# A change to a kernel

A Trainium2 kernel in raw Bass. Each change is traced through the code before it is run; then its result is given, and at the end why.

## The inputs

From the reference program:

~~~python
D_MODEL = 1024
BATCH = 1
SEQ = 256
DEPTH = 1
DEC_BATCH = 8
DEC_SEQ = 4
PAST_LEN = 2048
PAGE_SIZE = 128
H_A = 4
DK_A = 128
DV_A = 128
D_A = H_A * DK_A
DV_TOT_A = H_A * DV_A
HGRN_CHUNK = 64
H_B = 8
HD_B = 64
D_B = H_B * HD_B
LORA_W = 64
LORA_A = 64
LORA_G = 128
RW_START = 2 * D_A + 2 * DV_TOT_A
RW_COLS = 3 * D_B + LORA_W + LORA_A + LORA_G
GATE_START = RW_START + RW_COLS
D_IN = GATE_START + 2 * D_MODEL
N_EXPERTS = 32
TOP_K = 4
D_FF = 1024
SWIGLU_LIMIT = 7.0
SWIGLU_ALPHA = 1.702
MOE_BLOCK = 128
EPS = 1e-6
RWKV_GN_EPS = 64e-5
kernel_name = "hgrn2_rwkv7_gated_moe_decode_step"
_drawn_inputs = setup_inputs
def setup_inputs(seed: int = 0) -> dict:
    key = jax.random.key(seed)
    ks = jax.random.split(key, 32)
    def nrm(k, shape, scale):
        return jax.random.normal(k, shape, jnp.float32) * scale
    return {
        "x_prompt": nrm(ks[0], (BATCH, SEQ, D_MODEL), 1.0),
        "x_sample": nrm(ks[1], (DEC_BATCH, DEC_SEQ, D_MODEL), 1.0),
        "state_hgrn": nrm(ks[2], (DEPTH, DEC_BATCH, H_A, DK_A, DV_A), 0.5),
        "state_rwkv": nrm(ks[3], (DEPTH, DEC_BATCH, H_B, HD_B, HD_B), 0.3),
        "state_shift": nrm(ks[4], (DEPTH, DEC_BATCH, D_MODEL), 1.0),
        "norm1_w": 1.0 + nrm(ks[5], (DEPTH, D_MODEL), 0.02),
        "w_in": nrm(ks[6], (DEPTH, D_MODEL, D_IN), D_MODEL ** -0.5),
        "hgrn_lb_logits": nrm(ks[7], (DEPTH + 1, D_A), 0.5),
        "hgrn_gnorm_w": 1.0 + nrm(ks[8], (DEPTH, DV_A), 0.02),
        "rwkv_mu": jax.random.uniform(ks[9], (DEPTH, RW_COLS), jnp.float32),
        "rwkv_w0": nrm(ks[10], (DEPTH, D_B), 0.5),
        "rwkv_w2": nrm(ks[11], (DEPTH, LORA_W, D_B), 0.5 * LORA_W ** -0.5),
        "rwkv_a0": nrm(ks[12], (DEPTH, D_B), 0.1),
        "rwkv_a2": nrm(ks[13], (DEPTH, LORA_A, D_B), 0.5 * LORA_A ** -0.5),
        "rwkv_g2": nrm(ks[14], (DEPTH, LORA_G, D_B), LORA_G ** -0.5),
        "rwkv_k_k": 0.85 + nrm(ks[15], (DEPTH, D_B), 0.02),
        "rwkv_k_a": 1.0 + nrm(ks[16], (DEPTH, D_B), 0.02),
        "rwkv_r_k": nrm(ks[17], (DEPTH, H_B, HD_B), 0.1),
        "rwkv_ln_w": 1.0 + nrm(ks[18], (DEPTH, D_B), 0.02),
        "rwkv_ln_b": nrm(ks[19], (DEPTH, D_B), 0.02),
        "w_branch_a": nrm(ks[20], (DEPTH, DV_TOT_A, D_MODEL), DV_TOT_A ** -0.5),
        "w_branch_b": nrm(ks[21], (DEPTH, D_B, D_MODEL), D_B ** -0.5),
        "w_out": nrm(ks[22], (DEPTH, D_MODEL, D_MODEL), D_MODEL ** -0.5),
        "norm2_w": 1.0 + nrm(ks[23], (DEPTH, D_MODEL), 0.02),
        "router_w": nrm(ks[24], (DEPTH, D_MODEL, N_EXPERTS), D_MODEL ** -0.5),
        "router_b": nrm(ks[25], (DEPTH, N_EXPERTS), 0.01),
        "expert_w_gu": nrm(ks[26], (DEPTH, N_EXPERTS, D_MODEL, 2 * D_FF), D_MODEL ** -0.5),
        "expert_b_gu": nrm(ks[27], (DEPTH, N_EXPERTS, 2 * D_FF), 0.01),
        "expert_w_down": nrm(ks[28], (DEPTH, N_EXPERTS, D_FF, D_MODEL), D_FF ** -0.5),
        "expert_b_down": nrm(ks[29], (DEPTH, N_EXPERTS, D_MODEL), 0.01),
        "final_norm_w": 1.0 + nrm(ks[30], (D_MODEL,), 0.02),
    }
def setup_inputs(seed=0):
    import zlib
    import numpy as np
    out = dict(_drawn_inputs(seed))
    spreads = {}
    factors = {'rwkv_k_k': 3.53, 'expert_b_gu': 8.0, 'expert_b_down': 8.0, 'final_norm_w': 2.764}
    for name, (base, spread) in spreads.items():
        noise = np.random.default_rng([zlib.crc32(name.encode()), seed]).standard_normal(out[name].shape)
        drawn = base * np.exp(spread * noise) if base else spread * noise
        out[name] = __import__('jax').numpy.asarray(drawn.astype(out[name].dtype))
    for name, factor in factors.items():
        out[name] = (out[name] * factor).astype(out[name].dtype)
    return out
~~~

## The kernel

This version passes the check below. Parts that the changes do not touch are left out, as marked.

~~~python
from contextlib import ExitStack
import concourse.bass as bass
from concourse import mybir
P = 128
F32 = mybir.dt.float32
I32 = mybir.dt.int32
BF16 = mybir.dt.bfloat16
U32 = mybir.dt.uint32
ALU = mybir.AluOpType
ACT = mybir.ActivationFunctionType
AX = mybir.AxisListType
D = 1024
KT = D // P
NP_, NS = 256, 32
NB, TS = 8, 4
NT = NP_ + NS
NX = NT + NB
TILES = [(0, 128), (128, 128), (256, 32)]
HA, DA = 4, 128
HB, DB = 8, 64
DR = HB * DB
C = 32
NC_P = NP_ // C
FM = 4 * NT
NE, TOPK = 32, 4
DFF = 1024
EPS = 1e-6
GN_EPS = 64e-5
LIMIT, ALPHA = 7.0, 1.702
W_SCALE = -0.6065306597126334
SLOTS = 64
OVER = (NT * TOPK) // (SLOTS + 1)
BLOCKS = NE + OVER
TABS = BLOCKS + 2
TW = 7
RING, CH = 12, 2048
RING_MIX = 4
CPC = 256
N_IN = 23
MIX_CHUNKS = N_IN + 4 + 4
GU, DN = 4, 2
ECH = GU + DN
def bcast(ap, shape):
    return ap.to_broadcast(shape)
def layer_kernel(nc, x_prompt, x_sample, state_hgrn, state_rwkv, state_shift, norm1_w, w_in, hgrn_lb_logits,
# ... lines 46 to 50 left out
    with ctx:
        def sb(name, cols, dt=F32, rows=P):
            return ctx.enter_context(nc.sbuf_tensor(name, [rows, cols], dt))
        def sem(name):
            return ctx.enter_context(nc.semaphore(name))
        ring = sb("ring", RING * CH)
        arena = sb("arena", 28400)
        at = [0]
        def take(n):
            a = arena[:, at[0]:at[0] + n]
            at[0] += n
            return a
        ident = take(128)
        mask4 = take(512)
        lower = take(128)
        eye64 = take(64)
        ones64 = take(128)
        before = take(128)
        ones = take(128)
        gn_bc = take(128)
        off_lnw = at[0]
        bv = take(FM)
        rb_bc = take(32)
        off_lora = at[0]
        lora = take(512)
        g2 = take(512)
        scan_mask = take(FM)
        norm_bc = take(D)
        par = take(50)
        npar = take(42)
        smask = take(32)
        seqm = take(8)
# ... lines 83 to 89 left out
        xnT = take(KT * NX)
        fm = [take(FM) for _ in range(12)]
        tm = take(4 * 3 * 512)
# ... lines 93 to 97 left out
        PL, HR, ZR = scratch[:, 0:5952], scratch[:, 5952:11072], scratch[:, 11072:16384]
# ... lines 99 to 118 left out
        off3 = at[0] - 4 * 1536 - 12 * FM
# ... lines 120 to 122 left out
        bank = [ctx.enter_context(nc.psum_tensor(f"bank{i}", [P, 512], F32)) for i in range(8)]
        late = sb("late", 40)
        lt = [0]
        def ltake(n):
            a = late[:, lt[0]:lt[0] + n]
            lt[0] += n
            return a
        epsc = ltake(2)
        sgT = arena[:, off_lora:off_lora + 3 * 512]
        sq = arena[:, off_lora + 3 * 512:off_lora + 4 * 512]
        sq2 = fm[1][:, 0:1024]
        oaT = fm[5]
        ramp = ones64
        ramp_i = fm[11].bitcast(I32)[:, 0:2 * SLOTS]
        rw_sb = fm[9][:, 512:512 + KT * NE]
        tab = fm[11][:, 720:720 + TABS * TW]
        st3 = ltake(24)
        gselc, selc = ltake(2 * TW), st3[:, 15:18]
        obT = fm[6]
        mT = arena[:, off3 + 7 * FM:off3 + 9 * FM]
        btmp = PQ[:, 0:NT]
        xr = tm[:, 0:3 * D].rearrange("p (t d) -> p t d", t=3)
        x2 = tm[:, 3 * D:6 * D].rearrange("p (t d) -> p t d", t=3)
        res2 = fm[0][:, 0:D]
        x2T = xnT[:, 0:KT * NT]
        rt = [off3 + 2 * FM]
        def rtake(n):
            a = arena[:, rt[0]:rt[0] + n]
            rt[0] += n
            return a
        lg, v8, i8f, gk = rtake(96), rtake(24), rtake(24), rtake(12)
        gsum, Mk, M, Rk = rtake(6), rtake(384), rtake(96), rtake(96)
        dst_e, off_e, dest, Ck = rtake(96), rtake(NE), rtake(12), rtake(NE)
        nov, ovend, ramp64, btf = rtake(NE), rtake(NE), rtake(64), rtake(64)
        wte, pmod = rtake(96), rtake(1)
        qk, inb, sk = (rtake(3 * TABS * TOPK) for _ in range(3))
        le = qk[:, 0:(TABS - NE) * NE]
        wT = fm[1][0:NE, 0:NT]
        bt = ctx.enter_context(nc.sbuf_tensor("block_table", [1, 64], I32))
        nblk = ctx.enter_context(nc.sbuf_tensor("block_count", [1, 2], I32))
        i8 = ctx.enter_context(nc.sbuf_tensor("expert_index", [P, 24], U32))
        braw = arena[:, off_lora:off_lora + 2 * DFF]
        bdn = arena[0:NE, off_lnw:off_lnw + D]
        bgu3 = fm[6][:, 0:DFF].bitcast(BF16)
        glu, lin = fm[0][:, 0:512], fm[0][:, 512:1024]
        sig, act_s = fm[1][:, 0:512], fm[1][:, 512:1024]
        xg = fm[7][:, 0:512]
        xT, actT = fm[10][:, 0:512], fm[10][:, 512:1024]
        yo, GT = fm[9][:, 0:D], fm[8][:, 0:NT]
        sel, gsel = fm[11][:, 0:3 * SLOTS], fm[11][:, 256:256 + 6 * SLOTS]
        ind = fm[11][:, 640:704].bitcast(BF16)
        names = {}
        def S(name):
            if name not in names:
                names[name] = sem(name)
            return names[name]
        counts = {}
        def done(ins, name):
            ins.then_inc(S(name), 1)
            counts[name] = counts.get(name, 0) + 1
            return counts[name]
        def done_wait(eng, ins, name):
            eng.wait_ge(S(name), done(ins, name))
        ring_loaded = [sem(f"ring_loaded{i}") for i in range(RING_MIX)]
        wo_loaded = [sem(f"wo_loaded{n}") for n in range(2)]
        w_loaded = [sem(f"w_loaded{c}") for c in range(ECH)]
        w_used = sem("w_used")
# ... lines 190 to 193 left out
        def mix_chunk(n):
            s = n % RING_MIX if n < N_IN + 6 else n - (N_IN + 6) + RING_MIX
            slot = ring[:, s * CH:(s + 1) * CH]
            if n < N_IN:
                return slot.rearrange("p (k c) -> p k c", k=KT), v_in[:, :, starts[n]:starts[n] + CPC]
            n -= N_IN
            src, k0 = [(ba, 0), (ba, 2), (bb, 0), (bb, 2), (wo, 0), (wo, 2), (wo, 4), (wo, 6)][n]
            return slot.rearrange("p (k c) -> p k c", k=2), src[:, k0:k0 + 2, :]
        v_gu = expert_w_gu[0].rearrange("e (j p s) c -> e j p (s c)", p=P, s=2)
        v_dn = expert_w_down[0].rearrange("e (j p s) c -> e j p (s c)", p=P, s=4)
        def w_slot(c):
            s = 2 * c + RING_MIX if c < GU else 2 * (c - GU)
            return ring[:, s * CH:(s + 2) * CH]
        def w_load(eng, e, c):
            src = v_gu[bass.ds(e, 1), c] if c < GU else v_dn[bass.ds(e, 1), c - GU]
            eng.dma_start(w_slot(c), src.rearrange("e p c -> (e p) c")).then_inc(w_loaded[c], 16)
        extra = [(tm[:, 0:CH], "xr_loaded", 64), (braw, "braw_loaded", 64), (xnT[:, 0:CH], "shift_loaded", 32)]
        def w_load_half(eng, e, k):
            dst, loaded = (extra[k][0], S(extra[k][1])) if k < len(extra) else (gu_cols(k, 0, False), w_loaded[k // 2])
            src = v_gu[bass.ds(e, 1), k // 2, :, (k % 2) * 2 * DFF:(k % 2 + 1) * 2 * DFF]
            eng.dma_start(dst, src.rearrange("e p c -> (e p) c")).then_inc(loaded, 16)
        def gu_cols(k, x, first):
            if first and x == 1 and k < len(extra):
                return extra[k][0]
            return w_slot(k // 2)[:, (k % 2) * CH:(k % 2 + 1) * CH]
        def pe_w_wait(c, i, x):
            nc.tensor.wait_ge(w_loaded[c], i * 32 + 16 * (x + 1))
        def pe_gu_wait(k, i, x, first):
            if first and x == 1 and k < len(extra):
                nc.tensor.wait_ge(S(extra[k][1]), extra[k][2])
            elif k >= 2 and (k % 2 == 0 or (first and x == 1 and k == len(extra))):
                pe_w_wait(k // 2, i, x)
            elif k == 0:
                nc.tensor.wait_ge(w_loaded[0], i * 32 + 16 * (x + (1 if first else 0)))
        def acc(t, half):
            return bank[2 + 2 * t + half][:, :] if t < 2 else bank[7][NS * half:NS * half + NS, :]
        block = ctx.enter_context(nc.Block())
        def step_counts(**sizes):
            at_, out = 0, {}
            for name, n in sizes.items():
                out[name] = at_
                at_ += n
            return out
# ... lines 237 to 240 left out
        def pj_after(n):
            return 2 * (n + 1) if n < 11 else 27 if n < 13 else 32 if n < 15 else 32 + 2 * (n - 14)
        E_BLOCK = 32
        @block.sync
        def _(sp):
            for t, (o, n) in enumerate(TILES):
                src = x_prompt[0, o:o + n, :] if t < 2 else x_sample.rearrange("b t d -> (b t) d")
                sp.dma_start(xs[0:n, t, :], src).then_inc(S(f"x_loaded{t}"), 16)
            sp.dma_start(xn[NS:NS + NB, 2, :], state_shift[0]).then_inc(S("shift_loaded"), 16)
            sp.dma_start(norm_bc, norm1_w.partition_broadcast(P)).then_inc(S("norm_loaded"), 16)
            for n in list(range(N_IN + 4)) + [N_IN + 6, N_IN + 7, N_IN + 4, N_IN + 5]:
                if n == N_IN + 6:
                    sp.wait_ge(S("oa_done"), 3)
                    for t, (o, rows) in enumerate(TILES):
                        src = x_prompt[0, o:o + rows, :] if t < 2 else x_sample.rearrange("b t d -> (b t) d")
                        sp.dma_start(xr[0:rows, t, :], src).then_inc(S("xr_loaded"), 16)
                    sp.dma_start(norm_bc, norm2_w.partition_broadcast(P)).then_inc(S("norm_loaded"), 16)
                    sp.wait_ge(S("rws_out"), 16 * NB)
                if n >= RING_MIX and n < N_IN + 6:
                    m = n - RING_MIX
                    if m < N_IN:
                        sp.wait_ge(S("pj_done"), pj_after(m))
                    else:
                        sp.wait_ge(S("branch"), 8)
                if n == 1:
                    sp.wait_ge(S("par_loaded"), 16 * 11)
                dst, src = mix_chunk(n)
                sp.dma_start(dst, src).then_inc(ring_loaded[n % RING_MIX] if n < N_IN + 6 else wo_loaded[n - N_IN - 6], 16)
            for x in (0, 2, 3):
                sp.dma_start(braw[NE * x:NE * x + NE, :], expert_b_gu[0]).then_inc(S("braw_loaded"), 16)
            sp.wait_ge(S("merged"), 8)
            sp.dma_start(bdn, expert_b_down[0]).then_inc(S("bdn_loaded"), 16)
            sp.wait_ge(S("rwp_out"), 16)
            for c in range(1, GU):
                w_load(sp, 0, c)
            sp.wait_ge(S("wo_done"), 3)
            for c in [0] + list(range(GU, ECH)):
                w_load(sp, 0, c)
            w_load_half(sp, 1, 0)
            sp.wait_ge(S("xn_done"), 6)
            sp.dma_start(norm_bc, final_norm_w.partition_broadcast(P)).then_inc(S("norm_loaded"), 16)
            sp.wait_ge(S("bgu3"), 1)
            w_load_half(sp, 1, 1)
            sp.wait_ge(S("logits"), 1)
            w_load_half(sp, 1, 2)
            sp.wait_ge(w_used, 2)
            w_load_half(sp, 1, 3)
            for c in range(2, ECH):
                sp.wait_ge(w_used, c + 1)
                w_load(sp, 1, c)
            sp.wait_ge(S("blocks"), 1)
            with sp.Fori(1, sp.value_load(nblk[0:1, 1:2], min_val=NE - 1, max_val=TABS - 2)) as i:
                e = sp.value_load(bt[0:1, bass.ds(i + 1, 1)], min_val=0, max_val=NE - 1)
                for c in range(ECH):
                    sp.wait_ge(w_used, i * ECH + (c + 1))
                    w_load(sp, e, c)
            for t, (o, rows) in enumerate(TILES):
                sp.wait_ge(S("xn_done"), 6 + t + 1)
                dst = y_prompt[0, o:o + rows, :] if t < 2 else y_sample.rearrange("b t d -> (b t) d")
                sp.dma_start(dst, xr[0:rows, t, :]).then_inc(S("y_out"), 16)
            sp.wait_ge(S("shift_out"), 32)
            sp.wait_ge(S("hgrn_out"), 32)
            sp.wait_ge(S("rws_out"), 16 * NB)
            sp.wait_ge(S("rwp_out"), 16)
            sp.wait_ge(S("y_out"), 48)
        @block.tensor
        def _(pe):
            mm = nc.tensor.matmul
            def chunk_ready(n):
                if n < N_IN + 6:
                    pe.wait_ge(ring_loaded[n % RING_MIX], 16 * (n // RING_MIX + 1))
                else:
                    pe.wait_ge(wo_loaded[n - N_IN - 6], 16)
            pe.wait_ge(S("ident"), 1)
            for t, (o, n) in enumerate(TILES):
                pe.wait_ge(S("xn_done"), t + 1)
                if t == 2:
                    pe.wait_ge(S("shift_loaded"), 16)
                rows = n if t < 2 else NS + NB
                for k in range(KT):
# ... lines 321 to 326 left out
            def project(k, n, j, cols):
                slot, _ = mix_chunk(n)
                b = bank[k % 4] if k < E_BLOCK else bank[k % 2]
                for kt in range(KT):
                    i = mm(b[:, 0:cols], slot[:, kt, j * P:(j + 1) * P], xv[:, kt, 0:cols], start=(kt == 0), stop=(kt == KT - 1))
                done(i, "pj_done")
            def bank_free(k):
                if k >= E_BLOCK:
                    pe.wait_ge(S("pj_evac"), max(E_BLOCK, k - 1))
                elif k >= 4:
                    pe.wait_ge(S("pj_evac"), k - 3)
# ... lines 338 to 399 left out
            def gate_tile():
                k = gate_k[0]
                if k >= E_BLOCK + 16:
                    return
                gate_k[0] += 1
                n = 15 + (k - E_BLOCK) // 2
                if k % 2 == 0:
                    chunk_ready(n)
                bank_free(k)
                project(k, n, k % 2, NT)
            vR, At, Rt, Bn, Kn = fm[2], fm[5], fm[6], fm[7], fm[8]
            AR = arena[:, off3 + 5 * FM:off3 + 7 * FM].rearrange("p (a t) -> p a t", a=2)
            def smp_head(G, hh):
                q, r = 2 * G + hh // 2, slice(64 * (hh % 2), 64 * (hh % 2) + 64)
                return q, r, slice(NS * hh, NS * hh + NS), q * NT + NP_
            def smp_scores():
# ... lines 416 to 423 left out
                for G in range(2):
# ... lines 425 to 429 left out
                    done(i, "smp_pe")
                pe.wait_ge(S("pj_evac"), E_BLOCK)
                for G in range(2):
                    for b in range(NB):
# ... lines 434 to 495 left out
            def f4(a, h, o, n):
                return a[:, h * NT + o:h * NT + o + n]
# ... lines 498 to 572 left out
            def ob_sums(idx, src):
                n = 4 * NS if idx == 0 else 256
                done(mm(bank[3][:, 0:n], ones64, src[idx], start=True, stop=True), "ob_sums")
            pe.wait_ge(S("hg_o_evac"), 3)
            pe.wait_ge(S("hg_state"), 8)
            pe.wait_ge(S("rw_in"), 1)
            for u in range(4):
                t, G = u // 2, u % 2
# ... lines 581 to 658 left out
                for c in range(4):
                    r = slice(C * c, C * c + C)
                    for hh in range(4):
                        h, s, hp = 4 * G + hh, 64 * (hh % 2), hh // 2
                        W, TA = wta[r, hh * P:hh * P + 64], wta[r, hh * P + 64:(hh + 1) * P]
# ... lines 664 to 701 left out
            for t in range(3):
# ... lines 703 to 706 left out
                done(i, "gated_T")
            pe.wait_ge(S("pj_evac"), E_BLOCK + 16)
            for br in range(2):
                chunk_ready(N_IN + 2 * br)
# ... lines 711 to 715 left out
                for j in range(KT):
# ... lines 717 to 724 left out
                    if n == 2:
                        pe.wait_ge(S("ob_sq"), 5)
                        ob_sums(4, sq_buf)
            pe.wait_ge(S("xr_loaded"), 48)
            pe.wait_ge(S("rwp_end"), 1)
            for t, (o, rows) in enumerate(TILES):
# ... lines 731 to 733 left out
            def w_out_tile(t, k0, k1):
                o, rows = TILES[t]
                for kt in range(k0, k1):
# ... lines 737 to 739 left out
                    if t == 0:
                        pe.wait_ge(S("merged"), kt + 1)
                    for h in range(2):
                        i = mm(acc(t, h), mT[:, kt * NT + o:kt * NT + o + rows], slot[:, kt % 2, h * 512:(h + 1) * 512],
# ... lines 744 to 746 left out
            def x2_T(t):
                rows = TILES[t][1]
                pe.wait_ge(S("xn_done"), 3 + t + 1)
                if t == 1:
                    pe.wait_ge(S("x2T_evac"), 2)
                for k in range(KT):
                    b, c = (bank[k // 4], (k % 4) * P) if t < 2 else (bank[6], k * NS)
                    i = nc.tensor.transpose(b[:, c:c + rows], x2[0:rows, t, k * P:(k + 1) * P], ident[0:rows, 0:rows])
                    if k % 4 == 3 and (t < 2 or k == 7):
                        done(i, "x2T")
            def logits(t):
                o, rows = TILES[t]
                for kt in range(KT):
                    i = mm(bank[0][0:rows, t * NE:(t + 1) * NE], x2T[:, kt * NT + o:kt * NT + o + rows],
                           rw_sb[:, kt * NE:(kt + 1) * NE], start=(kt == 0), stop=(kt == KT - 1))
                return i
            def keep_busy(n):
                for _ in range(n):
                    mm(bank[1][:, 0:P], ident, ones, start=True, stop=True)
# ... lines 766 to 791 left out
            def pick():
                for t, (o, rows) in enumerate(TILES):
                    for h in range(2):
                        i = mm(bank[6][64 * h:64 * h + 64, :], sel[0:rows, t * SLOTS:(t + 1) * SLOTS],
                               x2[0:rows, t, h * 512:(h + 1) * 512], start=(t == 0), stop=(t == 2), skip_group_check=True)
                i.then_inc(S("picked"), 1)
            def pick_T():
                for q in range(4):
                    i = nc.tensor.transpose(bank[6][:, q * P:(q + 1) * P], xg[:, q * P:(q + 1) * P], ident)
                i.then_inc(S("picked_T"), 1)
            def gu_lhs(k):
                c = (k % 4) * P + SLOTS * (k // 4)
                return xT[:, c:c + SLOTS]
            def dn_lhs(j, r):
                return actT[:, r * P + SLOTS * j:r * P + SLOTS * (j + 1)]
            def b_down(t):
                o, rows = TILES[t]
                for h in range(2):
                    mm(acc(t, h), wT[:, o:o + rows], bdn[:, h * 512:(h + 1) * 512], start=False, stop=True, skip_group_check=True)
            def add(t):
                o, rows = TILES[t]
                for h in range(2):
                    i = mm(acc(t, h), GT[:, o:o + rows], yo[:, h * 512:(h + 1) * 512], start=False, stop=True,
                           skip_group_check=True)
                return i
# ... lines 817 to 885 left out
        def _(act):
            def fn(out, in_, f, **kw):
                return nc.scalar.activation(out, in_, f, **kw)
# ... lines 889 to 932 left out
            def recip(a):
                done_wait(act, fn(a, a, ACT.Ln, bias=ones[0:a.shape[0], 0:1]), "act_step")
                done(fn(a, a, ACT.Exp, scale=-1.0), "recip")
# ... lines 936 to 940 left out
            def evac_qf(k):
                act.wait_ge(S("pj_done"), k + 1)
                b, q = bank[k % 4][:, 0:NT], (k - 14) % 4
                cols = slice(q * NT, (q + 1) * NT)
                if k < 18:
                    fn(fm[10][:, cols], b, ACT.Copy)
                    i = fn(fm[11][:, cols], b, ACT.Exp, scale=-1.0)
                else:
                    i = fn(z0[:, cols], b, ACT.Exp, scale=-1.0)
                done(i, "pj_evac")
            def evac_ig(k):
                act.wait_ge(S("pj_done"), k + 1)
                dst, m = (hiT, hgT)[(k - 22) // 5], (k - 22) % 5
                if m < 4:
                    c = (m % 2) * 512 + CPC * (m // 2)
                    i = fn(dst[:, c:c + CPC], bank[k % 4][:, 0:CPC], ACT.Copy)
                else:
                    for x in range(2):
                        c = 1024 + CPC * x
                        i = fn(dst[0:NS, c:c + CPC], bank[k % 4][NS * x:NS * x + NS, 0:CPC], ACT.Copy)
                done(i, "pj_evac")
# ... lines 962 to 1021 left out
            def gate_evac():
                k = gate_k[0]
                if k >= E_BLOCK + 16:
                    return
                gate_k[0] += 1
                g = k - E_BLOCK
                act.wait_ge(S("pj_done"), k + 1)
                done(fn(gate[g // 4][:, (g % 4) * NT:(g % 4 + 1) * NT], bank[k % 2][:, 0:NT], ACT.Exp, scale=-1.0), "pj_evac")
# ... lines 1030 to 1057 left out
            act.dma_start(hgrn_p[0, 0].rearrange("h k v -> k h v"), sH[:, 3 * 512:4 * 512].rearrange("p (h v) -> p h v", h=HA))\
               .then_inc(S("hgrn_out"), 16)
            both = [(slice(0, P), 0, 2), (slice(0, NS), 2, 3)]
            def oa_factors():
                act.wait_ge(S("pj_evac"), E_BLOCK)
                for t, (o, rows) in enumerate(TILES):
                    for h in range(HA):
# ... lines 1065 to 1078 left out
            def ob_square(idx):
                act.wait_ge(S("ob_c"), idx + 1)
                done(fn(sq_buf[idx], y_buf[idx], ACT.Square), "ob_sq")
            def ob_rstd(idx):
                n = 4 * NS if idx == 0 else 256
                act.wait_ge(S("ob_sums"), 2 * idx + 2)
                done_wait(act, fn(sq_buf[idx], bank[3][:, 0:n], ACT.Ln, scale=1.0 / DB, bias=epsc[:, 1:2]), "act_step")
                done(fn(sq_buf[idx], sq_buf[idx], ACT.Exp, scale=-0.5), "ob_rstd")
            ya = yaT.rearrange("p (h c) -> p h c", h=4)
            for u in range(4):
# ... lines 1089 to 1112 left out
                done(fn(wta, bank[6][:, :], ACT.Copy), "rw_WT_evac")
                act.wait_ge(S("pj_evac"), E_BLOCK + 4 * (u + 1))
                done_wait(act, fn(gate[u], gate[u], ACT.Ln, bias=ones[:, 0:1]), "act_step")
                done(fn(gate[u], gate[u], ACT.Exp, scale=-1.0), "sgate")
                if u == 0:
# ... lines 1118 to 1144 left out
            def x2_evac(t):
                for k0 in (0, 4) if t < 2 else (0,):
                    act.wait_ge(S("x2T"), 2 * t + k0 // 4 + 1)
                    if t < 2:
                        i = fn(x2v[:, k0:k0 + 4, 128 * t:128 * t + 128], bank[k0 // 4].rearrange("p (k t) -> p k t", k=4), ACT.Copy)
                    else:
                        i = fn(x2v[:, :, NP_:NT], bank[6][:, 0:KT * NS].rearrange("p (k t) -> p k t", k=KT), ACT.Copy)
                    done(i, "x2T_evac")
            for t in range(3):
                if t == 2:
                    x2_evac(1)
                act.wait_ge(S("wo_done"), t + 1)
                residual_norm(t)
                if t == 1:
# ... lines 1159 to 1172 left out
            def act_pair(i):
                for x in range(2):
                    if x == 1:
                        act.wait_ge(S("gt_T"), i + 1)
                        act.wait_ge(S("added"), i + 1)
                        fn(GT, bank[6][:, 0:NT], ACT.Copy).then_inc(S("gt_evac"), 1)
                    act.wait_ge(S("glu_ready"), i * 2 + x + 1)
                    fn(sig, glu, ACT.Sigmoid, scale=ALPHA).then_inc(S("sig_ready"), 1)
                    act.wait_ge(S("picked"), i * 2 + x + 2)
                    fn(xg4, picked4, ACT.Copy).then_inc(S("xg_evac"), 1)
                    def rows_T():
                        act.wait_ge(S("picked_T"), i * 2 + x + 2)
                        fn(xT, bank[6][:, :], ACT.Copy).then_inc(S("rows_evac"), 1)
# ... lines 1186 to 1189 left out
                    if x == 1:
                        rows_T()
                    act.wait_ge(w_used, i * (2 * ECH) + ECH * (x + 1))
                    fn(yo[64 * x:64 * x + 64, 0:512], bank[1][0:64, :], ACT.Copy).then_inc(S("y_evac"), 1)
            act_pair(0)
            with act.Fori(1, act.value_load(nblk[0:1, 0:1], min_val=NE // 2, max_val=TABS // 2)) as i:
                act_pair(i)
            nc.scalar.preload_act_table_set("natural_log_exp_and_others")
            for t in range(3):
                act.wait_ge(S("wo_done"), 3 + t + 1)
                residual_norm(t)
        @block.vector
        def _(dve):
            v = nc.vector
            def step(ins, name="dve_step"):
                done_wait(dve, ins, name)
            def pc(a, c):
                return a[:, c:c + 1]
            def quarter(a, q):
                return a[:, q * NT:(q + 1) * NT]
# ... lines 1210 to 1269 left out
            def chunk_last(a):
                a4 = a.rearrange("p (q t) -> p q t", q=4)
                return (a4[:, :, 0:NP_].rearrange("p q (c j) -> p q c j", j=C)[:, :, :, C - 1],
                        a4[:, :, NP_:NT].rearrange("p q (c j) -> p q c j", j=TS)[:, :, :, TS - 1])
# ... lines 1274 to 1294 left out
            def chunks(a):
                a4 = a.rearrange("p (q t) -> p q t", q=4)
                return (a4[:, :, 0:NP_].rearrange("p q (c j) -> p q c j", j=C),
                        a4[:, :, NP_:NT].rearrange("p q (c j) -> p q c j", j=TS))
# ... lines 1299 to 1351 left out
            def hg_mask(n3, t):
                dve.wait_ge(S("hg_scores"), n3 + 1)
                if t < 2:
                    i = v.tensor_tensor(aT.rearrange("p (h t) -> p h t", h=4), bank[3].rearrange("p (h t) -> p h t", h=4),
                                        bcast(incl.unsqueeze(1), [P, 4, P]), ALU.mult)
                else:
                    i = v.tensor_tensor(aT[0:NS, 0:P].rearrange("p (h t) -> p h t", h=4),
                                        bank[3][0:NS, 0:P].rearrange("p (h t) -> p h t", h=4),
                                        bcast(smask[0:NS, :].unsqueeze(1), [NS, 4, NS]), ALU.mult)
                step(i, "hg_a")
            def hg_states(t):
                if t:
                    dve.wait_ge(S("hg_o"), 1)
                for c in range(4):
                    g = 4 * t + c
                    dve.wait_ge(S("hg_kv"), g + 1)
                    for h in range(HA):
                        a, b = (g % 5) * 512 + h * P, ((g + 1) % 5) * 512 + h * P
                        i = v.scalar_tensor_tensor(out=sH[:, b:b + P], in0=sH[:, a:a + P], scalar=pc(gamH, h * 16 + g),
                                                   in1=bank[4 + c][:, h * P:(h + 1) * P], op0=ALU.mult, op1=ALU.add)
                    step(i, "hg_state")
# ... lines 1373 to 1395 left out
            def heads(a, t, n, h=HB):
                return a[0:n, t * 512:(t + 1) * 512].rearrange("p (h c) -> p h c", h=h)
            def gate_a(t):
                n = TILES[t][1]
                c = slice(t * 512, (t + 1) * 512)
                dve.wait_ge(S("oa_in"), 1)
                step(v.tensor_tensor(hgT[0:n, c], hgT[0:n, c], sgT[0:n, c], ALU.mult))
                step(v.tensor_tensor(heads(hgT, t, n, HA), heads(hgT, t, n, HA), bcast(gn_bc[0:n, :].unsqueeze(1), [n, HA, DA]), ALU.mult))
                for h in range(HA):
                    a = slice(t * 512 + h * DA, t * 512 + (h + 1) * DA)
                    i = v.scalar_tensor_tensor(out=oH[0:n, a], in0=oH[0:n, a], scalar=stat[0:n, 24 + 4 * t + h:25 + 4 * t + h],
                                               in1=hgT[0:n, a], op0=ALU.mult, op1=ALU.mult)
                step(i, "oa_done")
            def ob_center(idx):
                n = 4 * NS if idx == 0 else 256
                dve.wait_ge(S("ob_sums"), 2 * idx + 1)
                step(v.scalar_tensor_tensor(out=y_buf[idx], in0=bank[3][:, 0:n], scalar=-1.0 / DB, in1=y_buf[idx], op0=ALU.mult,
                                            op1=ALU.add), "ob_c")
# ... lines 1414 to 1430 left out
            for u in range(4):
                t, G = u // 2, u % 2
                if u == 0:
                    dve.wait_ge(S("hgrn_out"), 32)
                else:
                    gate_a(u - 1)
# ... lines 1437 to 1483 left out
                    step(v.tensor_tensor(dst, dst, btmp, ALU.add), "merged")
            def onehot(out, c0, w, slots, weights=None):
                for t, (o, rows) in enumerate(TILES):
                    dst, src, s1 = out[0:rows, t * w + c0:t * w + c0 + SLOTS], ramp[0:rows, 0:SLOTS], slots[0:rows, t:t + 1]
                    if weights is None:
                        i = v.tensor_scalar(dst, src, s1, None, ALU.is_equal)
                    else:
                        i = v.tensor_scalar(dst, src, s1, weights[0:rows, t:t + 1], ALU.is_equal, ALU.mult)
                return i
            dve.wait_ge(S("norm_loaded"), 32)
            def norm_rows(n, dst):
                for t, (o, rows) in enumerate(TILES):
                    dve.wait_ge(S("rstd"), 3 * n + t + 1)
                    for h in range(2):
                        src = acc(t, h) if t < 2 else res2[0:rows, h * 512:(h + 1) * 512]
                        i = v.scalar_tensor_tensor(out=dst[0:rows, t, h * 512:(h + 1) * 512], in0=src, scalar=st3[0:rows, 12 + t:13 + t],
                                                   in1=norm_bc[0:rows, h * 512:(h + 1) * 512], op0=ALU.mult, op1=ALU.mult)
                    step(i, "xn_done")
            norm_rows(1, x2)
            dve.wait_ge(S("ramp"), 1)
            dve.wait_ge(S("logits"), 1)
            v.tensor_tensor(lg[0:NS, 64:96], bank[0][0:NS, 64:96], rb_bc[0:NS, :], ALU.add)
            step(v.tensor_tensor(lg[:, 0:64].rearrange("p (t e) -> p t e", t=2), bank[0][:, 0:64].rearrange("p (t e) -> p t e", t=2),
# ... lines 1507 to 1528 left out
            step(v.tensor_tensor(W4, M4, bcast(gk3.unsqueeze(3), k4), ALU.mult))
            step(v.tensor_reduce(wte.rearrange("p (t e) -> p t e", t=3), W4.rearrange("p t k e -> p t e k"), AX.X, ALU.add), "weights_ready")
            dve.wait_ge(S("ranks"), 1)
            v.tensor_copy(Rk[:, 0:64], bank[6][:, 0:64])
            v.tensor_copy(Rk[0:NS, 64:96], bank[6][0:NS, 64:96])
            step(v.tensor_copy(Ck, bank[6][:, 96:128]))
            R0, M0 = (a.rearrange("p (t e) -> p t e", t=3)[:, :, 0] for a in (Rk, M))
            step(v.scalar_tensor_tensor(out=selc, in0=R0, scalar=1.0, in1=M0, op0=ALU.add, op1=ALU.mult))
            step(v.tensor_scalar(selc, selc, -1.0, None, ALU.add))
            step(onehot(sel, 0, SLOTS, selc), "sel_ready")
            step(v.tensor_scalar(nov, Ck, float(SLOTS), None, ALU.is_gt))
            for j in range(2, (NT - 1) // SLOTS + 1):
                step(v.scalar_tensor_tensor(out=nov, in0=Ck, scalar=float(SLOTS * j), in1=nov, op0=ALU.is_gt, op1=ALU.add))
            step(v.tensor_tensor_scan(ovend, ones[:, 0:NE], nov, 0.0, ALU.mult, ALU.add))
            le3, j3 = le.rearrange("p (j e) -> p j e", e=NE), [P, TABS - NE, NE]
            v.tensor_copy(btf[:, 0:NE], ramp[:, 0:NE])
            v.tensor_scalar(Ck[0:1, 0:OVER], ramp[0:1, 0:OVER], 2.0, ovend[0:1, NE - 1:NE], ALU.mult, ALU.is_lt)
            step(v.tensor_tensor(le3, bcast(ovend.unsqueeze(1), j3), bcast(ramp[:, 0:TABS - NE].unsqueeze(2), j3), ALU.is_le))
            step(v.tensor_reduce(btf[:, NE:TABS], le3, AX.X, ALU.add))
# ... lines 1548 to 1576 left out
            LOOP_STEPS = 7
            def by_row(a, b):
                return a.rearrange("p (s b q) -> p b s q", s=4, b=2)[:, b]
            def gu_half(b, g):
                return bank[b].rearrange("p (q s g) -> p g s q", s=4, g=2)[:, g]
            def dve_pair(i):
# ... lines 1583 to 1590 left out
                for x in range(2):
                    dve.wait_ge(S("picked"), i * 2 + x + 1)
                    v.tensor_copy(selc, tab[:, bass.ds(i * (2 * TW) + TW * (x + 1), 3)]).then_inc(S("loop_step"), 1)
                    dve.wait_ge(S("loop_step"), i * LOOP_STEPS + 3 * x + 2)
                    onehot(sel, 0, SLOTS, selc).then_inc(S("sel_ready"), 1)
                    dve.wait_ge(S("sel_ready"), i * 2 + x + 2)
                    dve.wait_ge(w_used, i * (2 * ECH) + (ECH * x + GU))
                    for b in range(2):
                        ins = v.tensor_scalar(by_row(glu, b), gu_half(b, 0), LIMIT, None, ALU.min)
# ... lines 1600 to 1607 left out
                    v.tensor_tensor(act_s, lin, sig, ALU.mult).then_inc(S("act_ready"), 1)
                    dve.wait_ge(w_used, i * (2 * ECH) + ECH * (x + 1))
                    v.tensor_copy(yo[64 * x:64 * x + 64, 512:1024], bank[1][64:128, :]).then_inc(S("y_evac"), 1)
                    dve.wait_ge(S("act_ready"), i * 2 + x + 1)
            dve_pair(0)
# ... lines 1613 to 1617 left out
        def _(pool):
            g = nc.gpsimd
            def step(ins, name="pool_step"):
                done_wait(pool, ins, name)
            step(g.memset(epsc[:, 0:1], EPS), "eps")
            step(g.memset(ident, 0.0))
            step(g.affine_select(out=ident, in_=ident, compare_op=ALU.not_equal, fill=1.0, base=0, pattern=[[-1, P]],
                                 channel_multiplier=1), "ident")
            pool.dma_start(lora[0:64, :], rwkv_w2[0]).then_inc(S("const_loaded"), 16)
            pool.dma_start(lora[64:128, :], rwkv_a2[0]).then_inc(S("const_loaded"), 16)
            pool.dma_start(g2, rwkv_g2[0]).then_inc(S("const_loaded"), 16)
            pool.dma_start(rb_bc, router_b.partition_broadcast(P)).then_inc(S("const_loaded"), 16)
            step(g.memset(ones, 1.0))
            step(g.memset(mask4, 0.0))
# ... lines 1632 to 1637 left out
            def sel(out, op, base, pattern, mult, fill):
                return g.affine_select(out=out, in_=out, compare_op=op, fill=fill, base=base, pattern=pattern,
                                       channel_multiplier=mult)
# ... lines 1641 to 1659 left out
            step(sel(sm, ALU.is_ge, 0, [[-TS, NB], [0, TS]], 1, 0.0))
            pool.wait_ge(S("const_loaded"), 16 * 4)
            step(g.memset(epsc[:, 1:2], GN_EPS), "masks")
            for x in range(2):
# ... lines 1664 to 1675 left out
            def smp_state(s, a, b):
                return s[64 * (b % 2):64 * (b % 2) + 64, 512 * (b // 2):512 * (b // 2) + 512].rearrange("p (h k) -> p h k", h=HB), \
                    a[0, b].rearrange("h v k -> v h k")
            for b in range(NB):
                dst, src = smp_state(S_s, state_rwkv, b)
                pool.dma_start(dst, src).then_inc(S("s0_loaded"), 16)
            pool.wait_ge(S("hg_log"), 1)
            pool.wait_ge(S("bonus_done"), 4)
            pool.dma_start(s0h.rearrange("p (b h v) -> p (b h) v", b=NB, h=HA), state_hgrn[0].rearrange("b h k v -> k (b h) v"))\
                .then_inc(S("s0h_loaded"), 16)
            for q in range(4):
                pool.wait_ge(S("bonus_evac"), q + 1)
                step(g.tensor_scalar(bv[:, q * NT:(q + 1) * NT], bv[:, q * NT:(q + 1) * NT], par[:, 46 + q:47 + q], None, ALU.add), "smp_pool")
            pool.wait_ge(S("smp_act"), smp_act["stack"] + 2)
            for G in range(2):
                step(g.tensor_tensor(vexp_s[:, G * 512:(G + 1) * 512].rearrange("p (b v) -> p b v", b=NB),
                                     bcast(stk[:, G * 192:G * 192 + 64].unsqueeze(1), [P, NB, DB]),
                                     bcast(seqm.unsqueeze(2), [P, NB, DB]), ALU.mult), "smp_pool")
            pool.wait_ge(S("smp_act"), smp_act["s0"] + 4)
            step(g.tensor_tensor(S_s.rearrange("p (c v) -> p c v", v=DB), S0T.rearrange("p (c v) -> p c v", v=DB),
                                 bcast(gamS.unsqueeze(2), [P, 4 * NB, DB]), ALU.mult), "smp_pool")
            pool.wait_ge(S("smp_act"), smp_act["out"] + 4)
            for b in range(NB):
                src, dst = smp_state(S0T, rwkv_s, b)
                pool.dma_start(dst, src).then_inc(S("rws_out"), 16)
            pool.wait_ge(S("rw_in"), 1)
            pool.wait_ge(S("hgrn_out"), 32)
            pool.dma_start(rw_sb.rearrange("p (k e) -> p k e", k=KT), router_w[0].rearrange("(k p) e -> p k e", p=P))\
                .then_inc(S("router_loaded"), 16)
            pool.wait_ge(S("kn_done"), 4)
            pool.wait_ge(S("merged"), 8)
            step(g.iota(ramp_i.rearrange("p (a b) -> p a b", a=2), pattern=[[0, 2], [1, SLOTS]], base=0, channel_multiplier=0))
            step(g.tensor_copy(ramp, ramp_i))
            pool.wait_ge(S("rw_end"), 1)
            step(g.memset(lg, 0.0))
            step(g.memset(Rk, 0.0))
            for x in range(4):
                step(g.iota(ramp_i[NE * x:NE * x + NE, 0:1], pattern=[[0, 1]], base=0, channel_multiplier=1))
            step(g.tensor_copy(pmod, ramp_i[:, 0:1]))
            step(g.tensor_scalar(ramp64, ramp[:, 0:64], float(SLOTS), None, ALU.mult), "ramp")
            pool.wait_ge(S("braw_loaded"), 48)
            step(g.memset(bgu3[32:64, :], 0.0))
            step(g.tensor_copy(bgu3[0:32, :], braw[0:32, :]))
            step(g.tensor_copy(bgu3[64:128, :], braw[64:128, :]))
            for r in (slice(64, 128), slice(96, 128)):
                step(g.tensor_tensor(braw[r, :], braw[r, :], bgu3[r, :], ALU.subtract))
                i = g.tensor_copy(bgu3[r, :], braw[r, :])
                step(i, "bgu3" if r.start == 96 else "pool_step")
            pool.wait_ge(S("logits"), 1)
            g.memset(GT, 0.0).then_inc(S("gt_evac"), 1)
            for x in range(2):
                g.memset(yo[:, x * 512:(x + 1) * 512], 0.0).then_inc(S("y_evac"), 1)
_INS = ("x_prompt", "x_sample", "state_hgrn", "state_rwkv", "state_shift", "norm1_w", "w_in", "hgrn_lb_logits", "hgrn_gnorm_w",
        "rwkv_mu", "rwkv_w0", "rwkv_w2", "rwkv_a0", "rwkv_a2", "rwkv_g2", "rwkv_k_k", "rwkv_k_a", "rwkv_r_k", "rwkv_ln_w",
        "rwkv_ln_b", "w_branch_a", "w_branch_b", "w_out", "norm2_w", "router_w", "router_b", "expert_w_gu", "expert_b_gu",
        "expert_w_down", "expert_b_down", "final_norm_w")
_OUTS = ((1, NP_, D), (NB, TS, D), (1, 1, HA, DA, DA), (1, 1, HB, DB, DB), (1, 1, D), (1, NB, HA, DA, DA), (1, NB, HB, DB, DB),
         (1, NB, D))
def kernel(**inputs):
# ... lines 1735 to 1740 left out
    for name in _INS:
        a = _np.ascontiguousarray(inputs[name])
        arrays[f"in_{name}_dram"] = a
        args.append(nc.dram_tensor(f"in_{name}_dram", a.shape, _mybir.dt.from_np(a.dtype), kind="ExternalInput").ap())
    for i, shape in enumerate(_OUTS):
        args.append(nc.dram_tensor(f"out_{i}_dram", shape, _mybir.dt.float32, kind="ExternalOutput").ap())
# ... lines 1747 to 1750 left out
~~~

## The check

Each version is built for the chip and then run in the instruction-level simulator with its race detector on. The run must end, and the outputs must be finite and agree with the reference within bounds. A version can fail by a data race, a semaphore race, a deadlock, NaN or inf, wrong values, a read of memory that it has not written, or a refusal by the build. The simulator fills memory that was never written with NaN and refuses most reads of bytes that still belong to an earlier tile.

## Change 1, to the kernel above

~~~diff
--- before.py
+++ after.py
@@ -61,16 +61,16 @@
             at[0] += n
             return a
         ident = take(128)
+        ones64 = take(128)
+        before = take(128)
+        ones = take(128)
+        rb_bc = take(32)
+        off_mix = at[0]
         mask4 = take(512)
         lower = take(128)
         eye64 = take(64)
-        ones64 = take(128)
-        before = take(128)
-        ones = take(128)
         gn_bc = take(128)
-        off_lnw = at[0]
         bv = take(FM)
-        rb_bc = take(32)
         off_lora = at[0]
         lora = take(512)
         g2 = take(512)
@@ -133,8 +133,8 @@
         sq2 = fm[1][:, 0:1024]
         oaT = fm[5]
         ramp = ones64
-        ramp_i = fm[11].bitcast(I32)[:, 0:2 * SLOTS]
-        rw_sb = fm[9][:, 512:512 + KT * NE]
+        ramp_i = fm[11].bitcast(I32)[:, 1024:1024 + 2 * SLOTS]
+        rw_sb = xnT[:, CH:CH + KT * NE]
         tab = fm[11][:, 720:720 + TABS * TW]
         st3 = ltake(24)
         gselc, selc = ltake(2 * TW), st3[:, 15:18]
@@ -144,7 +144,7 @@
         xr = tm[:, 0:3 * D].rearrange("p (t d) -> p t d", t=3)
         x2 = tm[:, 3 * D:6 * D].rearrange("p (t d) -> p t d", t=3)
         res2 = fm[0][:, 0:D]
-        x2T = xnT[:, 0:KT * NT]
+        x2T = arena[:, off3 + 5 * FM:off3 + 7 * FM]
         rt = [off3 + 2 * FM]
         def rtake(n):
             a = arena[:, rt[0]:rt[0] + n]
@@ -161,14 +161,14 @@
         bt = ctx.enter_context(nc.sbuf_tensor("block_table", [1, 64], I32))
         nblk = ctx.enter_context(nc.sbuf_tensor("block_count", [1, 2], I32))
         i8 = ctx.enter_context(nc.sbuf_tensor("expert_index", [P, 24], U32))
-        braw = arena[:, off_lora:off_lora + 2 * DFF]
-        bdn = arena[0:NE, off_lnw:off_lnw + D]
-        bgu3 = fm[6][:, 0:DFF].bitcast(BF16)
+        braw = arena[:, off3 + 10 * FM:off3 + 10 * FM + 2 * DFF]
+        bdn = fm[9][0:NE, 0:D]
+        bgu3 = tm[:, CH:CH + DFF].bitcast(BF16)
         glu, lin = fm[0][:, 0:512], fm[0][:, 512:1024]
         sig, act_s = fm[1][:, 0:512], fm[1][:, 512:1024]
         xg = fm[7][:, 0:512]
         xT, actT = fm[10][:, 0:512], fm[10][:, 512:1024]
-        yo, GT = fm[9][:, 0:D], fm[8][:, 0:NT]
+        yo, GT = fm[8][:, 0:D], fm[7][:, 512:512 + NT]
         sel, gsel = fm[11][:, 0:3 * SLOTS], fm[11][:, 256:256 + 6 * SLOTS]
         ind = fm[11][:, 640:704].bitcast(BF16)
         names = {}
@@ -207,24 +207,25 @@
         def w_load(eng, e, c):
             src = v_gu[bass.ds(e, 1), c] if c < GU else v_dn[bass.ds(e, 1), c - GU]
             eng.dma_start(w_slot(c), src.rearrange("e p c -> (e p) c")).then_inc(w_loaded[c], 16)
-        extra = [(tm[:, 0:CH], "xr_loaded", 64), (braw, "braw_loaded", 64), (xnT[:, 0:CH], "shift_loaded", 32)]
+        AHEAD = 2
+        mix_area = arena[:, off_mix:off_mix + 2 * CH]
+        ahead = [(mix_area[:, 0:CH], "ahead_loaded", 16), (mix_area[:, CH:2 * CH], "ahead_loaded", 16),
+                 (xnT[:, 0:CH], "shift_loaded", 32), (tm[:, 0:CH], "xr_loaded", 64)]
         def w_load_half(eng, e, k):
-            dst, loaded = (extra[k][0], S(extra[k][1])) if k < len(extra) else (gu_cols(k, 0, False), w_loaded[k // 2])
+            dst, loaded, _ = ahead[k]
             src = v_gu[bass.ds(e, 1), k // 2, :, (k % 2) * 2 * DFF:(k % 2 + 1) * 2 * DFF]
-            eng.dma_start(dst, src.rearrange("e p c -> (e p) c")).then_inc(loaded, 16)
+            eng.dma_start(dst, src.rearrange("e p c -> (e p) c")).then_inc(S(loaded), 16)
         def gu_cols(k, x, first):
-            if first and x == 1 and k < len(extra):
-                return extra[k][0]
+            if first and x == 1 and k < 2 * AHEAD:
+                return ahead[k][0]
             return w_slot(k // 2)[:, (k % 2) * CH:(k % 2 + 1) * CH]
-        def pe_w_wait(c, i, x):
-            nc.tensor.wait_ge(w_loaded[c], i * 32 + 16 * (x + 1))
+        def pe_w_wait(c, i, x, first=False):
+            nc.tensor.wait_ge(w_loaded[c], i * 32 + 16 * (x + (1 if c >= AHEAD or first else 0)))
         def pe_gu_wait(k, i, x, first):
-            if first and x == 1 and k < len(extra):
-                nc.tensor.wait_ge(S(extra[k][1]), extra[k][2])
-            elif k >= 2 and (k % 2 == 0 or (first and x == 1 and k == len(extra))):
-                pe_w_wait(k // 2, i, x)
-            elif k == 0:
-                nc.tensor.wait_ge(w_loaded[0], i * 32 + 16 * (x + (1 if first else 0)))
+            if first and x == 1 and k < 2 * AHEAD:
+                nc.tensor.wait_ge(S(ahead[k][1]), ahead[k][2])
+            elif k % 2 == 0:
+                pe_w_wait(k // 2, i, x, first)
         def acc(t, half):
             return bank[2 + 2 * t + half][:, :] if t < 2 else bank[7][NS * half:NS * half + NS, :]
         block = ctx.enter_context(nc.Block())
@@ -266,30 +267,30 @@
                     sp.wait_ge(S("par_loaded"), 16 * 11)
                 dst, src = mix_chunk(n)
                 sp.dma_start(dst, src).then_inc(ring_loaded[n % RING_MIX] if n < N_IN + 6 else wo_loaded[n - N_IN - 6], 16)
+            sp.wait_ge(S("merged"), 8)
             for x in (0, 2, 3):
                 sp.dma_start(braw[NE * x:NE * x + NE, :], expert_b_gu[0]).then_inc(S("braw_loaded"), 16)
-            sp.wait_ge(S("merged"), 8)
             sp.dma_start(bdn, expert_b_down[0]).then_inc(S("bdn_loaded"), 16)
             sp.wait_ge(S("rwp_out"), 16)
             for c in range(1, GU):
                 w_load(sp, 0, c)
+            sp.dma_start(mix_area, v_gu[1, 0]).then_inc(S("ahead_loaded"), 16)
+            w_load_half(sp, 1, 2)
+            sp.wait_ge(S("wo_done"), 1)
+            w_load_half(sp, 1, 3)
             sp.wait_ge(S("wo_done"), 3)
             for c in [0] + list(range(GU, ECH)):
                 w_load(sp, 0, c)
-            w_load_half(sp, 1, 0)
             sp.wait_ge(S("xn_done"), 6)
             sp.dma_start(norm_bc, final_norm_w.partition_broadcast(P)).then_inc(S("norm_loaded"), 16)
-            sp.wait_ge(S("bgu3"), 1)
-            w_load_half(sp, 1, 1)
-            sp.wait_ge(S("logits"), 1)
-            w_load_half(sp, 1, 2)
-            sp.wait_ge(w_used, 2)
-            w_load_half(sp, 1, 3)
-            for c in range(2, ECH):
+            for c in range(ECH):
                 sp.wait_ge(w_used, c + 1)
-                w_load(sp, 1, c)
+                w_load(sp, 2 if c < AHEAD else 1, c)
+            for c in range(AHEAD, ECH):
+                sp.wait_ge(w_used, ECH + (c + 1))
+                w_load(sp, 2, c)
             sp.wait_ge(S("blocks"), 1)
-            with sp.Fori(1, sp.value_load(nblk[0:1, 1:2], min_val=NE - 1, max_val=TABS - 2)) as i:
+            with sp.Fori(2, sp.value_load(nblk[0:1, 1:2], min_val=NE - 1, max_val=TABS - 2)) as i:
                 e = sp.value_load(bt[0:1, bass.ds(i + 1, 1)], min_val=0, max_val=NE - 1)
                 for c in range(ECH):
                     sp.wait_ge(w_used, i * ECH + (c + 1))
@@ -1535,6 +1536,7 @@
             R0, M0 = (a.rearrange("p (t e) -> p t e", t=3)[:, :, 0] for a in (Rk, M))
             step(v.scalar_tensor_tensor(out=selc, in0=R0, scalar=1.0, in1=M0, op0=ALU.add, op1=ALU.mult))
             step(v.tensor_scalar(selc, selc, -1.0, None, ALU.add))
+            dve.wait_ge(S("bgu3"), 1)
             step(onehot(sel, 0, SLOTS, selc), "sel_ready")
             step(v.tensor_scalar(nov, Ck, float(SLOTS), None, ALU.is_gt))
             for j in range(2, (NT - 1) // SLOTS + 1):
@@ -1698,8 +1700,7 @@
             for b in range(NB):
                 src, dst = smp_state(S0T, rwkv_s, b)
                 pool.dma_start(dst, src).then_inc(S("rws_out"), 16)
-            pool.wait_ge(S("rw_in"), 1)
-            pool.wait_ge(S("hgrn_out"), 32)
+            pool.wait_ge(S("pj_done"), E_BLOCK + 16)
             pool.dma_start(rw_sb.rearrange("p (k e) -> p k e", k=KT), router_w[0].rearrange("(k p) e -> p k e", p=P))\
                 .then_inc(S("router_loaded"), 16)
             pool.wait_ge(S("kn_done"), 4)
@@ -1714,6 +1715,7 @@
             step(g.tensor_copy(pmod, ramp_i[:, 0:1]))
             step(g.tensor_scalar(ramp64, ramp[:, 0:64], float(SLOTS), None, ALU.mult), "ramp")
             pool.wait_ge(S("braw_loaded"), 48)
+            pool.wait_ge(S("wo_done"), 1)
             step(g.memset(bgu3[32:64, :], 0.0))
             step(g.tensor_copy(bgu3[0:32, :], braw[0:32, :]))
             step(g.tensor_copy(bgu3[64:128, :], braw[64:128, :]))
~~~

### Trace

1. The diff, in order.
 - Constants: `ones64`, `before`, `ones` and `rb_bc` move ahead of `off_mix`. `mask4`, `lower`, `eye64`, `gn_bc` and `bv` follow it, and `off_lnw` goes.
 - `ramp_i` moves within `fm[11]`; `rw_sb` moves to `xnT[:, 2048:2304]`.
 - `x2T` moves to offsets 5 FM to 7 FM.
 - `braw` goes to `fm[10]`/`fm[11]`, `bdn` to `fm[9]`, `bgu3` to `tm`, `yo` to `fm[8]`, `GT` to `fm[7]`.
 - `extra` becomes `ahead`, with four halves and semaphore `ahead_loaded`; the PE wait formulas change.
 - SP: bias loads follow `merged`; expert 1's first two chunks are loaded aside, and the `Fori` starts at 2.
 - DVE waits for `bgu3` before `sel`.
 - Pool waits for `pj_done` 48 instead of `rw_in` and `hgrn_out`, and adds a `wo_done` wait before `bgu3`.

2. Constant layout. FM is 4*288 = 1152. New offsets: `ident` 0, `ones64` 128, `before` 256, `ones` 384, `rb_bc` 512, `off_mix` 544, `mask4` 544, `lower` 1056, `eye64` 1184, `gn_bc` 1248, `bv` 1376, `off_lora` 2528. The old `off_lora` was 128+512+128+64+384+128+1152+32 = 2528 too, so nothing later moves. `mix_area` spans 544 to 4640. `scan_mask` spans 3552 to 4704 and `norm_bc` starts at 4704, which the area does not reach.

3. Does the `mix_area` DMA overwrite live constants? It is issued after `merged` 8 and `rwp_out` 16. `gn_bc` is last read by `gate_a(2)` at u=3; `lora`, `g2`, `sgT`, `sq`, `bv` and the masks serve the mixers that feed `merged`. The prompt state output is covered by `rwp_out`. Routing keeps `ident`, `ones`, `before`, `ramp` and `rb_bc`, all below 544. Some routing lines of PE are not printed, so a late use of `lower` there is undecidable; no printed line reads it late.

4. Views over `fm`. `off3` is the start of `fm[0]`, consistent with `AR` at 5 FM matching `At, Rt = fm[5], fm[6]`.
 - `x2T` needs 8*288 = 2304 = 2 FM and fits `fm[5..6]` exactly. `oaT` and `obT` there are read by the branch matmuls before `merged`; ACT writes `x2T` only after a transpose that follows `wo_done` 1.
 - The router scratch starts at 2 FM. Its takes sum to 1199 + 3*612 = 3035, below 3*1152 = 3456, so it stops short of `fm[5]`.

5. `mT` is `fm[7..8]`. Could `GT` (`fm[7]` 512 to 800) or `yo` (`fm[8]` 0 to 1024) hit it? The Pool memsets follow `pool.wait_ge(S("logits"), 1)`. Logits follow the normalised rows of all tiles, hence all the output matmuls. `xg` ends at 512, so `GT` begins beside it. `bdn` occupies `fm[9]`, which `yo` has left. These close.

6. `braw` covers `fm[10]` and `fm[11][:, 0:896]`. DVE's `sel` at `fm[11]` 0 to 192 would overwrite it while Pool converts it. The new `dve.wait_ge(S("bgu3"), 1)` precedes `onehot(sel...)`, and the printed block table work follows. `xT` in `fm[10]` is written after `picked`, which needs `sel`. `ramp_i` spans 1024 to 1152, outside `braw`. `tab` spans 720 to 720+51*7 = 1077 and overlaps `ramp_i`, but DVE waits for `ramp` after Pool's last read of it. The SP load itself waits for `merged` 8. Whether the last state update still reads `fm[9..11]` then lies in unprinted lines; the old Pool code already wrote `fm[11]` after `merged`, before `rw_end`.

7. `bgu3` at `tm` 2048 to 3072 is exactly `xr` of tile 2. Who reads that? PE waits `xr_loaded` 48 and runs a loop over all three tiles before `w_out_tile`. Its body is not printed, but it precedes the output tiles, and the Trainium skill's TensorE page states that MATMULs complete in program order. `wo_done` 1 then covers those reads, and Pool has that wait. The final `xr` write comes after the expert blocks, so it also follows the bias reads. The early half 3 load into `tm[:, 0:2048]` has the same `wo_done` 1 guard. `x2` starts at 3072 and is untouched.

8. `xnT`. `rw_sb` ends at 2304, within 8*296 = 2368. Its DMA follows `pj_done` 48, all 32+16 projections, so PE has finished reading `xnT`. Half 2 goes to `xnT[:, 0:2048]`, disjoint, after `merged`. The removed `rw_in` and `hgrn_out` waits: DVE itself waits for `hgrn_out` 32 at u=0 and u work requires `rw_in`, so `merged` 8 carries both to later Pool writes.

9. Ahead semaphores. `ahead_loaded` gets one increment of 16 and both halves wait for 16; the single DMA covers 4096 columns, matching `v_gu[1, 0]` as [128, 4096]. `shift_loaded` reaches 32, its second increment issued long after PE's wait for 16. `xr_loaded` reaches 48+16 = 64, the fourth after `wo_done` 1 and thus after PE's wait for 48. `braw_loaded` ends at 48.

10. Weight counts.
 - Block 0: each `w_loaded[c]` is 16; PE waits 16 at x=0, since `first` gives +1 for c below 2.
 - Block 1, c=0,1: PE reads `ahead[0..3]`. For c=2..5, SP loads expert 1 after `w_used` 3..6, giving 32; PE waits 16*(1+1) = 32.
 - Block 2: c=0,1 were loaded after `w_used` 1 and 2, giving 32; PE at i=1, x=0 waits 32+0 = 32. c=2..5 are loaded after `w_used` 9..12, giving 48; PE waits 32+16 = 48.
 - Block 3: `Fori` i=2 reads `bt[3]` and waits 12+c+1, after block 2's use. PE waits 48 for c below 2 and 64 otherwise.
 - Middle block 10, i=5, x=0: 160 for c=0 and 176 for c=2; these equal the tenth and eleventh loads.
 - The last trip keeps the old upper bound, so the final block agrees. The first 32 table entries are `ramp`, so hard-coded experts 1 and 2 are right.

11. Could chunks 0 and 1 be overwritten too early? Block 1 no longer reads those slots, so `w_used` 1 and 2 suffice. The early expert 1 loads do not touch `w_slot(0)`, which still waits for `wo_done` 3 because the output weights sit in ring slots 4 and 5.

12. New waits against cycles. SP reaches `w_used` 12 before it reads `bt`; PE needs only already issued loads for blocks 0 and 1. DVE waits for `bgu3`, which needs `braw_loaded`, `wo_done` 1 and Pool steps, none of which needs `sel`. Pool waits for `pj_done` 48 before `ramp`; gate projections do not need `ramp` or the router weights. No cycle appears.

13. Weighing: the riskiest accesses are Pool's `bgu3` over `xr` tile 2, closed by `pool.wait_ge(S("wo_done"), 1)`, and `sel` over `braw`, closed by the DVE wait for `bgu3`. The remaining doubt is in unprinted late readers of `fm[9..11]` and the masks. The printed lines forecast a pass.

Verdict before the run: it passes the check (chance of passing: 77 in 100).

### Result

The version passed the check. It also gave the right result on a Trainium2 chip.

## Why change 1 passed

A near version failed with a semaphore race:

~~~text
SemaphoreRace: PE (I-2239) waits for semaphore $126 bdn_loaded >= 16, which can be met by SP (I-124) (incremented it to 16) and also by SP (I-129) (incremented it to 32): on hardware the wait may pass after either.
~~~

From that version to this one:

~~~diff
--- before.py
+++ after.py
@@ -210,5 +210,5 @@
         AHEAD = 2
         mix_area = arena[:, off_mix:off_mix + 2 * CH]
-        ahead = [(mix_area[:, 0:CH], "bdn_loaded", 32), (mix_area[:, CH:2 * CH], "bdn_loaded", 32),
+        ahead = [(mix_area[:, 0:CH], "ahead_loaded", 16), (mix_area[:, CH:2 * CH], "ahead_loaded", 16),
                  (xnT[:, 0:CH], "shift_loaded", 32), (tm[:, 0:CH], "xr_loaded", 64)]
         def w_load_half(eng, e, k):
@@ -275,5 +275,5 @@
             for c in range(1, GU):
                 w_load(sp, 0, c)
-            sp.dma_start(mix_area, v_gu[1, 0]).then_inc(S("bdn_loaded"), 16)
+            sp.dma_start(mix_area, v_gu[1, 0]).then_inc(S("ahead_loaded"), 16)
             w_load_half(sp, 1, 2)
             sp.wait_ge(S("wo_done"), 1)
~~~

The change sends early expert weights to new places and reuses counters for them, so each added increment must be unable to meet an older wait. The riskiest is the `mix_area` load. SP issues it after `merged` 8 and `rwp_out` 16, with no wait on PE's read of `bdn`. The line that keeps it right is `sp.dma_start(mix_area, v_gu[1, 0]).then_inc(S("ahead_loaded"), 16)`: one DMA, one counter, and both `ahead` halves wait for 16.

In the near version that DMA incremented `bdn_loaded`. The message shows PE waiting for 16, which I-124 or I-129 could satisfy; likely these are the `bdn` load and the `mix_area` load. Nothing ordered the second increment after that wait or after the first increment. The rule is in the message, and the Trainium skill's DMA page gives the chip side: two DMAs in flight on one semaphore can fill each other's count, because the engines finish independently.

The counters still shared are ordered. `xr_loaded` gets its fourth increment after `sp.wait_ge(S("wo_done"), 1)`, and PE's `pe.wait_ge(S("xr_loaded"), 48)` precedes the output matmuls. `shift_loaded` rises to 32 after `merged` 8, while PE's wait for 16 precedes its projections.

The trace in hindsight. The forecast was right. Step 9 decided it: one 16-count DMA on `ahead_loaded`, with the shared `shift_loaded` and `xr_loaded` ordered behind PE's earlier waits. It did not name `bdn_loaded`, whose wait the near version broke. The recount gives the same values: scratch 3035, `tab` end 1077, block 3 waits 48 and 64, block 10 waits 160 and 176. Steps 3 and 6 left late readers of the masks and of `fm[9..11]` to unprinted lines, and step 6 leaned on the old Pool code; step 7 relied on an unprinted loop body. The passing run found no fault there in the simulator, and the chip run gave a right result, though it does not prove those orders.

To carry over. When an added DMA increments an existing semaphore, find every lower wait on it and the line that orders the new increment after that wait or after the increments that the wait counts. If none exists, as with `bdn_loaded`, the count does not say which load landed.
